# A change to a kernel

A Trainium2 kernel in Tile. Each change is traced through the code before it is run; then its result is given, and at the end why.

## The inputs

From the reference program:

~~~python
D_MODEL = 2048
BATCH = 1
SEQ = 256
DEPTH = 2
CHUNK = 64
Q_BLOCK = 128
MEM_LEN = 256
N_A_LAYERS = DEPTH // 2
N_B_LAYERS = DEPTH - N_A_LAYERS
MIX_WIDTH = D_MODEL
MEM_HEADS = 4
MEM_HEAD_DIM = D_MODEL // 16
MEM_WIDTH = MEM_HEADS * MEM_HEAD_DIM
TOK_WIDTH = MIX_WIDTH - MEM_WIDTH
LRU_WIDTH = TOK_WIDTH
LRU_BLOCKS = 12
LRU_BLOCK_DIM = LRU_WIDTH // LRU_BLOCKS
CONV_WIDTH = 4
LRU_C = 8.0
V_HEAD_DIM = 128
MLA_HEADS = TOK_WIDTH // V_HEAD_DIM
QK_NOPE_DIM = 128
QK_ROPE_DIM = 64
QK_HEAD_DIM = QK_NOPE_DIM + QK_ROPE_DIM
Q_LORA_RANK = 768
KV_LORA_RANK = 512
ROPE_THETA = 10000.0
A_IN_WIDTH = 2 * LRU_WIDTH + MEM_WIDTH
B_IN_WIDTH = Q_LORA_RANK + MEM_WIDTH
D_FF = 4 * D_MODEL
EPS = 1e-6
kernel_name = "yoco_rglru_mla_memory_trunk"
~~~

The reference program's inputs, by name, type and shape:

~~~text
x: float32 [1, 256, 2048]
mem: float32 [1, 256, 2048]
positions: int32 [1, 256]
g_mix_pre: float32 [2, 2048]
g_mix_post: float32 [2, 2048]
g_mlp_pre: float32 [2, 2048]
g_mlp_post: float32 [2, 2048]
g_mem: float32 [2, 2048]
w_mem_k: float32 [2, 2048, 512]
w_mem_v: float32 [2, 2048, 512]
w_o: float32 [2, 2048, 2048]
w_ff1: float32 [2, 2048, 8192]
w_ff2: float32 [2, 8192, 2048]
a_w_in: float32 [1, 2048, 3584]
a_conv_w: float32 [1, 4, 1536]
a_conv_b: float32 [1, 1536]
a_w_rgate: float32 [1, 12, 128, 128]
a_b_rgate: float32 [1, 1536]
a_w_igate: float32 [1, 12, 128, 128]
a_b_igate: float32 [1, 1536]
a_lambda: float32 [1, 1536]
b_w_in: float32 [1, 2048, 1280]
b_g_qa: float32 [1, 768]
b_w_qb: float32 [1, 768, 2304]
kv_g_in: float32 [2048]
kv_w_down: float32 [2048, 576]
kv_g_latent: float32 [512]
kv_w_up: float32 [512, 3072]
~~~

## The kernel

This version passes the check below. Parts that the changes do not touch are left out, as marked.

~~~python
import math
from collections import deque
from contextlib import ExitStack
import concourse.bass as bass
import concourse.tile as tile
from concourse import mybir
from concourse.masks import make_identity
from concourse._compat import with_exitstack
F32 = mybir.dt.float32
F32R = mybir.dt.float32r
I32 = mybir.dt.int32
AF = mybir.ActivationFunctionType
ALU = mybir.AluOpType
AX = mybir.AxisListType
P = 128
T = 256
NT = T // P
D = 2048
KD = D // P
EPS = 1e-6
LRU = 1536
NCH = LRU // P
# ... lines 23 to 26 left out
PARTS = [(0, 512), (512, 512), (1024, 512), (1536, 256), (1792, 256)]
# ... lines 28 to 30 left out
def split_const(x, pieces, bits):
    out = []
    for _ in range(pieces):
        m, e = math.frexp(x)
        top = math.ldexp(math.floor(math.ldexp(m, bits)), e - bits)
        out.append(top)
        x -= top
    out.append(x)
    return out
@with_exitstack
def trunk(ctx: ExitStack, tc: tile.TileContext, a: dict, out: bass.AP):
    nc = tc.nc
    cp = ctx.enter_context(tc.tile_pool(name="cp", bufs=1))
# ... lines 44 to 49 left out
    def enter(name, bufs=1):
        phase.close()
        return phase.enter_context(tc.tile_pool(name=name, bufs=bufs))
# ... lines 53 to 55 left out
    bg = deque()
    active = []
    def advance(e):
        want = next(e[0], 0)
        if want == 0:
            active.remove(e)
        else:
            e[1] = want
    def run(n):
        for e in [e for e in active if e[1] == n]:
# ... lines 66 to 68 left out
        if bg and bg[0] is None:
            if active:
                return
            bg.popleft()
        if bg:
            item = bg.popleft()
# ... lines 75 to 80 stand in the diff
            run(2)
    def aux():
        return ax.tile([P, 512], F32, name="aux", tag="aux")
    def small(n, name):
        return sp.tile([P, n], F32, name=name, tag=name, bufs=4)
    def sums(m, name):
        return sp.tile([P, NT, m], F32, name=name, tag=name, bufs=2)
    def scr(n, name):
        if n <= 256:
            return sp.tile([P, 256], F32, name=name, tag="s256", bufs=6)[:, :n]
        return sp.tile([P, 512], F32, name=name, tag="s512", bufs=5)[:, :n]
    def high(dst_hi, src, g=None):
        if g is None:
            nc.scalar.copy(out=dst_hi, in_=src)
        else:
            nc.scalar.activation(dst_hi, src, AF.Copy, scale=g)
    def low(dst_lo, dst_hi, src, g=None):
        if g is None:
            nc.vector.tensor_tensor(out=dst_lo, in0=src, in1=dst_hi.bitcast(F32), op=ALU.subtract)
        else:
            nc.vector.scalar_tensor_tensor(
                out=dst_lo, in0=src, scalar=g, in1=dst_hi.bitcast(F32), op0=ALU.mult, op1=ALU.subtract
            )
    class Gemm:
        def __init__(self, src, nk, n, kts=None, gain=None, single=0):
            self.src, self.nk, self.n, self.gain, self.groups, self.W = src, nk, n, gain, [], {}
            for kt in range(src.shape[0] // P) if kts is None else kts:
                last = self.groups[-1] if self.groups else None
                if last and len(last) < nk and last[-1] + 1 == kt and len(self.groups) > single:
                    last.append(kt)
                else:
                    self.groups.append([kt])
# ... lines 113 to 115 left out
    load_cap = 1 << 30
    def load():
        nonlocal n_loaded
        G, i = stream[n_loaded]
        ks, n = G.groups[i], G.n
        nk = len(ks)
        raw = wp.tile([P, 1024], F32, name="wraw", tag="wraw", bufs=RAW)[:, : nk * n]
        src = G.src[ks[0] * P : (ks[-1] + 1) * P, :].rearrange("(k p) n -> p k n", p=P)
        nc.sync.dma_start(out=raw.rearrange("p (k n) -> p k n", k=nk), in_=src)
        G.W[i] = raw
        n_loaded += 1
    def convert_high():
        nonlocal n_high
        G, i = stream[n_high]
        raw, ks, n = G.W[i], G.groups[i], G.n
        nk = len(ks)
        hi = wp.tile([P, 1024], F32R, name="whi", tag="whi", bufs=HELD)[:, : nk * n]
        if G.gain is None:
            high(hi, raw)
# ... lines 135 to 143 left out
        (raw, hi), ks, n = G.W[i], G.groups[i], G.n
# ... lines 145 to 163 left out
        return xp.tile([P, 4, 512], F32R, name="X", tag="X")
    def gemm(G, X, bcols=(), a=None, evac_b=None, evac_a=None, pre=None, after=None, halves=None):
# ... lines 166 to 171 left out
        def by_features(i):
            ks, hi, lo = G.W[i]
            for j, b in enumerate(bcols):
                for k, kt in enumerate(ks):
                    Xk = X[kt // 4][:, kt % 4, :]
                    first, last = (i, k) == (0, 0), (i, k) == (last_group, len(ks) - 1)
                    nc.tensor.matmul(psb[j], hi[:, k, b : b + P], Xk, start=first, stop=False)
                    nc.tensor.matmul(psb[j][:, 256:512], lo[:, k, b : b + P], Xk[:, 0:256], start=False, stop=last)
                if i == last_group:
                    evac_b(j, psb[j])
        def by_tokens(t, i):
            ks, hi, lo = G.W[i]
            for k, kt in enumerate(ks):
                Xk = X[kt // 4][:, kt % 4, :]
                xh, xl = Xk[:, t * P : (t + 1) * P], Xk[:, 256 + t * P : 256 + (t + 1) * P]
                first, last = (i, k) == (0, 0) and not (one_bank and t), (i, k) == (last_group, len(ks) - 1)
                kw = dict(skip_group_check=True) if one_bank else {}
                nc.tensor.matmul(psa[t], xh, a(hi[:, k, :]), start=first, stop=False, **kw)
                nc.tensor.matmul(psa[t], xh, a(lo[:, k, :]), start=False, stop=False, **kw)
                nc.tensor.matmul(psa[t], xl, a(hi[:, k, :]), start=False, stop=last, **kw)
                if last and not one_bank:
                    evac_a(t, psa[t])
                elif last and t:
                    for u in range(NT):
                        evac_a(u, psa[u])
        for i, ks in enumerate(groups):
# ... lines 198 to 200 left out
            if pre is not None:
                pre(ks[0])
            if a is not None and i == 0:
                na = a(G.W[0][1][:, 0, :]).free_size()
                one_bank = na <= 256 and halves is None
# ... lines 206 to 211 left out
            if a is not None:
                by_tokens(0, i)
                if halves is None:
                    by_tokens(1, i)
            if halves is None:
# ... lines 217 to 220 left out
        if halves is not None:
            for i in range(len(groups)):
                by_tokens(1, i)
                n_used += 1
                halves(i)
    def join(dst, ps, rows=None):
        c = sp.tile([P, T], F32, name="corr", tag="corr", bufs=4)
        nc.scalar.copy(out=c, in_=ps[:, 256:512])
        if rows is None:
            nc.vector.tensor_tensor(out=dst, in0=ps[:, 0:256], in1=c, op=ALU.add)
        else:
# ... lines 232 to 242 stand in the diff
        junk = sp.tile([P, 512], mybir.dt.bfloat16, name="junk", tag="junk", bufs=1)
        nc.scalar.activation(junk[:, :n], src, AF.Square, accum_out=dst)
    def rstd(dst, ss, n):
        m = dst.free_size()
        v = small(NT, "var")[:, :m]
        nc.vector.tensor_reduce(out=v, in_=ss, axis=AX.X, op=ALU.add)
        nc.vector.tensor_scalar(out=v, in0=v, scalar1=1.0 / n, scalar2=EPS, op0=ALU.mult, op1=ALU.add)
        nc.gpsimd.tensor_tensor(out=dst, in0=v, in1=neghalf[:, :m], op=ALU.pow)
    def turn(X, q, src, gain=None):
        kn = src[0].free_size() // P
        todo = []
        for k0 in range(0, kn, 2):
            ps = aux()
            for k in range(k0, k0 + 2):
                for t in range(NT):
                    c = (k - k0) * T + t * P
                    nc.tensor.transpose(ps[:, c : c + P], src[t][:, k * P : (k + 1) * P], ident)
            if gain is None:
                hi, lo = X[q][:, k0 : k0 + 2, 0:256], X[q][:, k0 : k0 + 2, 256:512]
                todo.append((hi, lo, ps.rearrange("p (k n) -> p k n", k=2), None))
                continue
            for k in range(k0, k0 + 2):
                c = (k - k0) * T
                todo.append((X[q][:, k, 0:256], X[q][:, k, 256:512], ps[:, c : c + T], gain(4 * q + k)))
        for hi, lo, ps, g in todo:
            high(hi, ps, g)
        yield 1
        for hi, lo, ps, g in todo:
            low(lo, hi, ps, g)
    def features(X, src, r, gain):
        n = src.shape[2]
        def one(q):
# ... lines 275 to 282 stand in the diff
    ident = cp.tile([P, P], F32, name="ident")
    make_identity(nc, ident)
    ones = cp.tile([P, P], F32, name="ones")
    nc.gpsimd.memset(ones, 1.0)
    neghalf = cp.tile([P, NT], F32, name="neghalf")
    nc.gpsimd.memset(neghalf, -0.5)
    def rows(srcs, n, name):
        st = scr(P, name + "_st")
# ... lines 291 to 297 stand in the diff
            nc.tensor.transpose(ps[:, :n], st[:n, :], ident[:n, :n])
            nc.vector.tensor_copy(out=pt, in_=ps[:, :n])
        return pt, finish
    by_layer = lambda name: a[name].rearrange("l (k p) -> (l k) p", p=P)
    pM, finish_M = rows([(32, by_layer("g_mem"))], 32, "pM")
    def other_rows():
        pB = rows([(32, by_layer("g_mix_pre")), (32, by_layer("g_mlp_pre")), (16, a["kv_g_in"].rearrange("(k p) -> k p", p=P))], 80, "pB")
        pA = rows(
            [(48, a["a_conv_w"].rearrange("l j (c p) -> (l j c) p", p=P))]
            + [(12, by_layer(name)) for name in ("a_conv_b", "a_b_rgate", "a_b_igate", "a_lambda")]
            + [(6, by_layer("b_g_qa")), (4, a["kv_g_latent"].rearrange("(c p) -> c p", p=P))],
            106, "pA",
        )
        return pB, pA
# ... lines 312 to 318 stand in the diff
        n_, z, u, s2, acc = (cp.tile([P, NCH], F32, name=f"sp{i}") for i in range(5))
        lam = pA[:, 84:96]
# ... lines 321 to 326 stand in the diff
        nc.vector.tensor_tensor(out=s2, in0=z, in1=z, op=ALU.mult)
        nc.vector.tensor_scalar(out=acc, in0=s2, scalar1=1.0 / 17, scalar2=1.0 / 15, op0=ALU.mult, op1=ALU.add)
# ... lines 329 to 338 stand in the diff
    rh_row = cp.tile([P, T], F32, name="rh_row")
    rh = [cp.tile([P, NT], F32, name=f"rh{i}") for i in range(2)]
    mkT = cp.tile([P, MH, T], F32, name="mkT")
    mv = cp.tile([P, NT, 512], F32, name="mv")
    qmT = cp.tile([P, MH, T], F32, name="qmT")
    mem_t = a["mem"].rearrange("b (t p) d -> p (b t) d", p=P)
    x_t = a["x"].rearrange("b (t p) d -> p (b t) d", p=P)
    out_t = out.rearrange("b (t p) d -> p (b t) d", p=P)
    def stats(dst, src):
        ss = sums(4, "ss")
        for t in range(NT):
            for q in range(4):
                sumsq(ss[:, t, q : q + 1], src[:, t, 512 * q : 512 * (q + 1)])
                if q % 2:
                    yield 1
        rstd(dst, ss, D)
    def mem_keys(l, X, **kw):
        def ev(j, ps):
            join(mkT[:, j, :], ps, rmem_row)
        gemm(K[l], X, bcols=(0, 128, 256, 384), evac_b=ev, **kw)
    def mem_values(l, X, **kw):
        def ev(t, ps):
            nc.scalar.activation(mv[:, t, :], ps, AF.Copy, scale=rmem[:, t : t + 1])
        gemm(V[l], X, a=lambda w: w, evac_a=ev, **kw)
    def softmax_rows(e, scores, parts, scale):
        n = len(parts)
        mx, sm, ri = small(n, "mx"), small(n, "sm"), small(n, "ri")
        for i, (lo, hi) in enumerate(parts):
            nc.vector.tensor_reduce(out=mx[:, i : i + 1], in_=scores[:, lo:hi], axis=AX.X, op=ALU.max)
        nc.vector.tensor_scalar(out=mx, in0=mx, scalar1=-scale, scalar2=None, op0=ALU.mult)
        yield 1
        for i, (lo, hi) in enumerate(parts):
            nc.scalar.activation(
                e[:, lo:hi], scores[:, lo:hi], AF.Exp, bias=mx[:, i : i + 1], scale=scale, accum_out=sm[:, i : i + 1]
# ... lines 373 to 377 left out
    def mem_head(hd, X):
        yield 2
        sc = aux()
# ... lines 381 to 384 left out
        e = scr(512, "e")
        yield from softmax_rows(e, sc, ((0, 256), (256, 512)), P**-0.5)
        yield 2
        pt = aux()
        for t in range(NT):
            for m in range(NT):
                nc.tensor.transpose(
                    pt[:, m * T + t * P : m * T + (t + 1) * P], e[:, t * T + m * P : t * T + (m + 1) * P], ident
                )
        ps = scr(512, "pt")
# ... lines 395 to 408 left out
    def mix_out(l, X, phase_name, halves=None, then=None):
        got = []
        ss = sums(len(PARTS), "ssp")
        firsts = iter(PARTS)
        def pre(kt):
            if kt == 8 and not got:
                if l == 1:
                    flush()
                yp = enter(phase_name)
                y = yp.tile([P, NT, D], F32, name="y", tag="y", bufs=1)
                got.extend((y, post_gain(a["g_mix_post"][l : l + 1, :], yp), yp))
        for q, (n0, n) in enumerate(PARTS):
            c = slice(n0, n0 + n)
            last = halves is not None and q == len(PARTS) - 1
            if q == 2 and then is not None:
                then()
            def ev(t, ps):
                y, g, _ = got
                sumsq(ss[:, t, q : q + 1], ps)
                def times_gain(q=q, c=c):
                    if q == 0:
                        yield 1
                    nc.vector.tensor_tensor(out=y[:, t, c], in0=ps, in1=g[:, c], op=ALU.mult)
                if q == 0:
                    bg.append(times_gain())
                else:
                    next(times_gain(), None)
                if last:
                    halves.evac(t, got[0], ss)
            gemm(WO[l][q], X, a=lambda w: w, evac_a=ev, pre=pre, halves=halves.after if last else None)
        return got[0], ss, got[2]
    def add(y, r, t, q):
        c = slice(512 * q, 512 * (q + 1))
        nc.vector.scalar_tensor_tensor(
            out=h[:, t, c], in0=y[:, t, c], scalar=r[:, t : t + 1], in1=h[:, t, c], op0=ALU.mult, op1=ALU.add
        )
    def residual(y, ss, gain, X):
        r = small(NT, "ry")
        def scale():
            rstd(r, ss, D)
            return
            yield
        def one(q):
            for t in range(NT):
                add(y, r, t, q)
            yield 2
            X.append(xtile())
            yield from turn(X, q, [h[:, t, 512 * q : 512 * (q + 1)] for t in range(NT)], gain)
        return [scale()] + [one(q) for q in range(4)]
    class Mixed:
        def __init__(self, gain, X):
            self.gain, self.X, self.r, self.ps = gain, X, small(NT, "ry"), {}
        def evac(self, t, y, ss):
            self.y = y
# ... lines 463 to 481 stand in the diff
                self.X.extend(xtile() for _ in range(4))
                convert_high()
                self.up(0, 0)
                self.up(0, 1)
                feed_low()
                self.up(0, 2)
                self.up(0, 3)
            elif i == 1:
                convert_high()
                self.turn(0, 0)
                self.high(0, 0)
            elif i == 2:
                convert_high()
# ... lines 495 to 507 stand in the diff
            self.turn(1, 1)
            self.high(1, 1)
            self.turn(0, 2)
            yield 1
            self.low(1, 1)
            self.up(1, 2)
            self.high(0, 2)
            yield 2
            self.turn(1, 2)
            self.high(1, 2)
            yield 1
            self.low(0, 2)
            self.low(1, 2)
            self.up(1, 3)
            yield 2
            self.turn(0, 3)
            self.high(0, 3)
            self.turn(1, 3)
            yield 1
            self.low(0, 3)
            self.high(1, 3)
            yield 1
            self.low(1, 3)
# ... lines 531 to 545 stand in the diff
                self.leave(0)
    def mlp(l, X, yp, halves=None, first=(), then=None):
        y = yp.tile([P, NT, D], F32, name="y", tag="y", bufs=1)
        g = post_gain(a["g_mlp_post"][l : l + 1, :], yp)
        ss = sums(len(PARTS), "ssp")
        ss4 = sums(4, "ss4")
        r2 = small(NT, "r2")
        rh = small(NT, "rhm")
# ... lines 554 to 561 stand in the diff
                F.append(xtile())
                def ev(j, ps, F=F[-1]):
                    s = scr(T, "fs")
                    join(s, ps)
                    def square():
                        nc.vector.scalar_tensor_tensor(out=s, in0=s, scalar=0.0, in1=s, op0=ALU.max, op1=ALU.mult)
                        nc.scalar.copy(out=F[:, j, 0:256], in_=s)
                        yield 1
                        nc.vector.tensor_tensor(
                            out=F[:, j, 256:512], in0=s, in1=F[:, j, 0:256].bitcast(F32), op=ALU.subtract
                        )
                    bg.append(square())
                gemm(UP[l][b][c], X, bcols=(0, 128, 256, 384), evac_b=ev)
            return F
        def down(b, F):
            final = b == NB - 1
            parts = PARTS if final and halves is None else BLOCKS
            sq = ss if parts is PARTS else ss4
            for q, (n0, n) in enumerate(parts):
                c = slice(n0, n0 + n)
                last = final and halves is not None and q == 3
                def ev(t, ps):
                    dst = y[:, t, c]
                    if b == 0:
                        nc.scalar.activation(dst, ps, AF.Copy, scale=r2[:, t : t + 1])
                    else:
                        nc.vector.scalar_tensor_tensor(
                            out=dst, in0=ps, scalar=r2[:, t : t + 1], in1=dst, op0=ALU.mult, op1=ALU.add
# ... lines 590 to 600 stand in the diff
        for b in range(NB):
            nxt = up(b + 1) if b + 1 < NB else None
            if nxt is None and then is not None:
                then()
            sq = down(b, F)
            F = nxt
        return y, sq
    mem_x = dp.tile([4, P, 4, 512], F32R, name="mem_x")
    def mem_again(X):
        for q in range(4):
            X.append(xtile())
            nc.gpsimd.dma_start(out=X[-1], in_=mem_x[q])
# ... lines 613 to 617 left out
    def plan_keys(l):
        K[l] = Gemm(a["w_mem_k"][l], 2, 512, gain=g_mem[l])
    def plan_values(l, **kw):
        V[l] = Gemm(a["w_mem_v"][l], 2, 512, gain=g_mem[l], **kw)
    def plan_out(l, kts):
        WO[l] = [Gemm(a["w_o"][l][:, n0 : n0 + n], 1024 // n, n, kts=kts) for n0, n in PARTS]
    def plan_mlp(l, narrow):
        w1, w2 = a["w_ff1"][l], a["w_ff2"][l]
        def up(b):
            UP[l][b] = [Gemm(w1[:, n0 : n0 + 512], 2, 512) for n0 in (b * 1024, b * 1024 + 512)]
        up(0)
        for b in range(NB):
            if b + 1 < NB:
                up(b + 1)
# ... lines 632 to 636 left out
    for g in range(3):
        WX.append(Gemm(wi[:, 512 * g : 512 * (g + 1)], 2, 512))
        WG.append(Gemm(wi[:, LRU + 512 * g : LRU + 512 * (g + 1)], 2, 512))
# ... lines 640 to 644 left out
    WC = [Gemm(wb[:, 384 * c : 384 * (c + 1)], 2, 384, gain=gain_of("mix1")) for c in range(2)]
    WL = [Gemm(a["kv_w_down"][:, 288 * c : 288 * (c + 1)], 3, 288, gain=gain_of("kv")) for c in range(2)]
    WQ.append(Gemm(wb[:, QR : QR + 512], 2, 512, gain=gain_of("mix1")))
    WQB, WKV = [], []
    for g in range(3):
        WQB.append(Gemm(a["b_w_qb"][0][:, 768 * g : 768 * (g + 1)], 1, 768))
# ... lines 651 to 662 stand in the diff
        XM.append(xtile())
        yield from turn(XM, q, chunks[q])
        nc.gpsimd.dma_start(out=mem_x[q], in_=XM[q])
# ... lines 666 to 707 stand in the diff
    convert_high()
# ... lines 709 to 722 stand in the diff
    late.update(mix1=g_mix[1], kv=g_kv)
    conv_w = lambda j, c: pA[:, 12 * j + c : 12 * j + c + 1]
    conv_b, b_r, b_i = col(pA, 48), col(pA, 60), col(pA, 72)
    g_qa, g_lat = col(pA, 96), col(pA, 102)
# ... lines 727 to 740 stand in the diff
        xi = lp.tile([P, 4, T], F32, name="xi", tag="xi", bufs=1)
        st = lp.tile([P, 4, T], F32, name="st", tag="st", bufs=1)
        av = lp.tile([P, 4, T], F32, name="av", tag="av", bufs=1)
        gw = lp.tile([P, 2, 4, P], F32, name="gw", tag="gw", bufs=1)
        nc.gpsimd.dma_start(out=gw[:, 0], in_=a["a_w_rgate"][0, 4 * g : 4 * g + 4].rearrange("c d e -> d c e"))
        nc.gpsimd.dma_start(out=gw[:, 1], in_=a["a_w_igate"][0, 4 * g : 4 * g + 4].rearrange("c d e -> d c e"))
        def ev_x(j, ps, g=g, th=th, xi=xi, av=av, gw=gw):
            c = 4 * g + j
            xb = lp.tile([P, T + 4], F32, name="xb", tag="xb", bufs=4)
            nc.vector.memset(xb[:, 0:4], 0.0)
            join(xb[:, 4:], ps)
            def conv():
                xc = lp.tile([P, T], F32, name="xc", tag="xc", bufs=3)
                nc.scalar.activation(xc, xb[:, 4:], AF.Identity, scale=conv_w(3, c), bias=conv_b(c))
                yield 1
                for w in (2, 1, 0):
                    nc.vector.scalar_tensor_tensor(
                        out=xc, in0=xb[:, w + 1 : w + 1 + T], scalar=conv_w(w, c), in1=xc, op0=ALU.mult, op1=ALU.add
                    )
                yield 2
                gp = aux()
# ... lines 762 to 781 stand in the diff
            def recur(j=j, th=th, xi=xi, st=st, av=av):
                nc.vector.scalar_tensor_tensor(
                    out=th[:, j, :], in0=av[:, j, :], scalar=1.0, in1=th[:, j, :], op0=ALU.add, op1=ALU.mult
                )
                nc.vector.scalar_tensor_tensor(
# ... lines 787 to 792 stand in the diff
                    out=xi[:, j, :], data0=th[:, j, :], data1=st[:, j, :], initial=0.0, op0=ALU.mult, op1=ALU.add
                )
            bg.append(recur())
        XO[g] = xo = []
        def ev_g(j, ps, xi=xi, xo=xo):
            ga = lp.tile([P, T], F32, name="ga", tag="ga", bufs=5)
            join(ga, ps)
            def gelu():
                if not xo:
                    xo.append(xtile())
                X = xo[0]
                w, s = scr(T, "gw_"), scr(T, "gs")
                c0 = math.sqrt(2.0 / math.pi)
                nc.scalar.activation(w, ga, AF.Square)
                yield 1
                nc.vector.scalar_tensor_tensor(
                    out=w, in0=w, scalar=1.0 / 0.044715, in1=ga, op0=ALU.add, op1=ALU.mult
                )
                nc.scalar.activation(s, w, AF.Tanh, scale=c0 * 0.044715)
# ... lines 812 to 818 stand in the diff
                nc.vector.tensor_tensor(out=X[:, j, 256:512], in0=w, in1=X[:, j, 0:256].bitcast(F32), op=ALU.subtract)
            bg.append(gelu())
        gemm(WG[g], XA, bcols=(0, 128, 256, 384), evac_b=ev_g)
    gemm(WQ[0], XA, bcols=(0, 128, 256, 384), evac_b=lambda j, ps: join(qmT[:, j, :], ps))
    flush()
    XO = [x[0] for x in XO[:3]] + [xtile()]
    for hd in range(0, MH, 2):
        bg.append((mem_head(hd, XO[3]), mem_head(hd + 1, XO[3])))
    cc = cp.tile([P, NT, 64], F32, name="cc")
    ss_ = cp.tile([P, NT, 64], F32, name="ss_")
    def rope_tables(pool):
        pos = pool.tile([P, NT], I32, name="pos")
        nc.gpsimd.dma_start(out=pos, in_=a["positions"].rearrange("b (t p) -> p (b t)", p=P))
        posf = pool.tile([P, NT], F32, name="posf")
        nc.vector.tensor_copy(out=posf, in_=pos)
        ang = pool.tile([P, NT, 32], F32, name="ang")
        for i in range(32):
            nc.gpsimd.memset(ang[:, :, i : i + 1], 10000.0 ** (-i / 32))
        err, m = (pool.tile([P, NT, 32], F32, name=n) for n in ("aerr", "am"))
        for t in range(NT):
            nc.vector.tensor_scalar_mul(ang[:, t, :], ang[:, t, :], posf[:, t : t + 1])
        nc.vector.memset(err, 0.0)
        def turns(period):
            nc.vector.tensor_scalar(out=m, in0=ang, scalar1=1.0 / period, scalar2=MAGIC, op0=ALU.mult, op1=ALU.add)
            nc.vector.tensor_scalar_add(m, m, -MAGIC)
        def take(dst, c):
            nc.vector.scalar_tensor_tensor(out=dst, in0=m, scalar=-c, in1=dst, op0=ALU.mult, op1=ALU.add)
        for k in (20, 10, 0):
            period = 2 * math.pi * 2.0**k
            c = split_const(period, 2, 12)
            turns(period)
# ... lines 850 to 855 stand in the diff
        for x in c:
# ... lines 857 to 867 stand in the diff
    y, ss, yp = mix_out(0, XO, "ya", then=lambda: mem_again(XM))
# ... lines 869 to 884 stand in the diff
    rq = cp.tile([P, NT], F32, name="rq")
    ssq = sums(2, "ssq")
    for c in range(2):
        def ev(t, ps):
            dst = cq[:, t, 384 * c : 384 * (c + 1)]
            nc.scalar.activation(dst, ps, AF.Copy, scale=rh[1][:, t : t + 1])
            sumsq(ssq[:, t, c : c + 1], dst)
# ... lines 892 to 897 stand in the diff
    for c in range(2):
        def ev(t, ps):
            nc.scalar.activation(ckv[:, t, 288 * c : 288 * (c + 1)], ps, AF.Copy, scale=rh[1][:, t : t + 1])
        gemm(WL[c], XB, a=lambda w: w, evac_a=ev)
    mask = cp.tile([P, 384], F32, name="mask")
# ... lines 903 to 905 left out
    def rope(dst, src, t, n):
        u, w = scr(256, "ru")[:, : n * 64], scr(256, "rw")[:, : n * 64]
        u, w = (x.rearrange("p (h c) -> p h c", c=64) for x in (u, w))
        c_, s_ = (x[:, t : t + 1, :].to_broadcast([P, n, 64]) for x in (cc, ss_))
        nc.vector.tensor_tensor(out=u, in0=src, in1=c_, op=ALU.mult)
        nc.vector.tensor_tensor(out=w, in0=src, in1=s_, op=ALU.mult)
        nc.vector.tensor_tensor(out=dst[:, :, 0:32], in0=u[:, :, 0:32], in1=w[:, :, 32:64], op=ALU.subtract)
        nc.vector.tensor_tensor(out=dst[:, :, 32:64], in0=u[:, :, 32:64], in1=w[:, :, 0:32], op=ALU.add)
    XL = []
    ssl = sums(1, "ssl")
# ... lines 916 to 921 stand in the diff
    kpT = cp.tile([P, 2, T], F32, name="kpT")
    def rope_key():
        for t in range(NT):
            rope(kpe[:, t, 0, 0:1, :], ckv[:, t : t + 1, KVR:], t, 1)
            nc.vector.tensor_copy(out=kpe[:, t, 1, 1, :], in_=kpe[:, t, 0, 0, :])
            yield 1 if t == 0 else 2
        ps = aux()
        for o in range(2):
            for t in range(NT):
                nc.tensor.transpose(
                    ps[:, o * T + t * P : o * T + (t + 1) * P], kpe[:, t, o].rearrange("p a c -> p (a c)"), ident
                )
        nc.vector.tensor_copy(out=kpT.rearrange("p a c -> p (a c)"), in_=ps)
    bg.append(rope_key())
    gemm(WQ[1], XB, bcols=(0, 128, 256, 384), evac_b=lambda j, ps: join(qmT[:, j, :], ps, rh_row))
    flush()
    XO = [None] * 4
    XO[3] = xtile()
    for hd in range(MH):
        bg.append(mem_head(hd, XO[3]))
    ap_ = enter("attn", 2)
    scale = 192**-0.5
    def head(j, X, qn, kn, v, qp):
        yield 2
        sc = aux()
        for lo, q, n in ((0, 0, P), (P, P, T)):
            dst = sc[:, lo : lo + n]
            nc.tensor.matmul(dst, qn[:, j, q : q + P], kn[:, j, 0:n], start=True, stop=False)
            nc.tensor.matmul(dst, qp[:, j // 2, q : q + P], kpT[:, j % 2, 0:n], start=False, stop=True)
        e = scr(512, "e")[:, 0:384]
        nc.vector.tensor_tensor(out=e, in0=sc[:, 0:384], in1=mask, op=ALU.add)
        yield 1
        yield from softmax_rows(e, e, ((0, P), (P, 384)), scale)
        yield 2
        pt = aux()
        for i in range(3):
            nc.tensor.transpose(pt[:, i * P : (i + 1) * P], e[:, i * P : (i + 1) * P], ident)
        ps = scr(512, "pt")[:, 0:384]
        nc.scalar.copy(out=ps, in_=pt[:, 0:384])
        yield 2
        o = aux()[:, 0:T]
        nc.tensor.matmul(o, v[:, 0, j * P : (j + 1) * P], ps[:, 0:T], start=True, stop=False)
        nc.tensor.matmul(o[:, P:T], v[:, 1, j * P : (j + 1) * P], ps[:, T:384], start=False, stop=True)
        high(X[:, j, 0:256], o)
        yield 1
        low(X[:, j, 256:512], X[:, j, 0:256], o)
    for g in range(3):
# ... lines 969 to 973 left out
        def ev_qa(t, ps, qr=qr):
# ... lines 975 to 980 left out
        def turn_q(qr=qr, qp=qp):
# ... lines 982 to 984 left out
            ps = aux()
            for i in range(2):
                for t in range(NT):
                    nc.tensor.transpose(
                        ps[:, i * T + t * P : i * T + (t + 1) * P],
                        qr[:, t, 2 * i : 2 * i + 2, :].rearrange("p a c -> p (a c)"), ident,
                    )
            nc.scalar.copy(out=qp.rearrange("p a c -> p (a c)"), in_=ps)
        bg.append(turn_q())
# ... lines 994 to 999 left out
                a=lambda w: w.rearrange("p (h c) -> p h c", c=256)[:, :, 128:256], evac_a=ev_v,
            )
        XO[g] = xtile()
        heads = [head(j, XO[g], qn, kn, v, qp) for j in range(4)]
        bg.extend(heads if g < 2 else [tuple(heads[:2]), tuple(heads[2:])])
# ... lines 1005 to 1011 stand in the diff
    "a_lambda", "b_w_in", "b_g_qa", "b_w_qb", "kv_g_in", "kv_w_down", "kv_g_latent", "kv_w_up",
]
def kernel(**inputs):
    import numpy as np
    import concourse.bacc as bacc
    from concourse.bass_utils import run_bass_kernel_spmd as run
# ... lines 1018 to 1023 left out
    out = nc.dram_tensor("out_0_dram", (1, T, D), F32, kind="ExternalOutput").ap()
# ... lines 1025 to 1028 left out
~~~

## The check

Each version is built for the chip and then run in the instruction-level simulator with its race detector on. The run must end, and the outputs must be finite and agree with the reference within bounds. A version can fail by a data race, a semaphore race, a deadlock, NaN or inf, wrong values, a read of memory that it has not written, or a refusal by the build. The simulator fills memory that was never written with NaN and refuses most reads of bytes that still belong to an earlier tile. Tile gives a tile its slot at its first write; tiles of one tag take their slots in the order in which the code first writes them, while other ready work may be reordered; a deadlock over slots is found when the kernel is built. The race detector takes semaphore waits and drains, with what follows from them, as order. Queue order serves between TensorE's matmuls and transposes, except in the row-tile case below; on another engine it does not order a compute instruction's write after an earlier compute instruction's read, whatever the distance. It also counts as data races, when nothing orders them, two engines on one PSUM bank and 32-partition quadrant, reads included; two matmuls from different row tiles of one tiling mode into one bank and quadrant; and two Pool instructions in which different Q7 cores both read or both write the same 16 partitions, the cores being counted from each operand's start partition. A wait on an engine's compute instruction covers its earlier compute instructions. Most reads of SBUF or PSUM bytes last written under another tensor's name are refused, padding included.

## Change 1, to the kernel above

~~~diff
--- before.py
+++ after.py
@@ -75,6 +75,9 @@
             for g in item if isinstance(item, tuple) else (item,):
                 active.append([g, 1])
                 advance(active[-1])
+    def wait():
+        return
+        yield
     def flush():
         while bg or active:
             run(1)
@@ -232,11 +235,13 @@
             nc.vector.tensor_tensor(out=c, in0=ps[:, 0:256], in1=c, op=ALU.add)
             nc.vector.tensor_tensor(out=dst, in0=c, in1=rows, op=ALU.mult)
     def as_row(dst, r):
+        diag = scr(T, "diag")
+        for t in range(NT):
+            nc.vector.tensor_scalar_mul(diag[:, t * P : (t + 1) * P], ident, r[:, t : t + 1])
+        yield 2
         ps = aux()
         for t in range(NT):
-            diag = scr(P, "diag")
-            nc.vector.tensor_scalar_mul(diag, ident, r[:, t : t + 1])
-            nc.tensor.matmul(ps[:, t * P : (t + 1) * P], ones, diag, start=True, stop=True)
+            nc.tensor.matmul(ps[:, t * P : (t + 1) * P], ones, diag[:, t * P : (t + 1) * P], start=True, stop=True)
         nc.vector.tensor_copy(out=dst, in_=ps[:, 0:T])
     def sumsq(dst, src):
         n = src.free_size()
@@ -275,8 +280,10 @@
             c = slice(512 * q, min(n, 512 * (q + 1)))
             hn = [scr(c.stop - c.start, "hn") for _ in range(NT)]
             for t in range(NT):
-                nc.vector.tensor_scalar_mul(hn[t], src[:, t, c], r[:, t : t + 1])
-            yield 2
+                (nc.vector if n < D else nc.gpsimd).tensor_scalar_mul(hn[t], src[:, t, c], r[:, t : t + 1])
+            yield 1 if n == D else 2
+            if n == D:
+                yield 2
             X.append(xtile())
             yield from turn(X, q, hn, gain)
         return [one(q) for q in range((n + 511) // 512)]
@@ -291,7 +298,7 @@
         pt = cp.tile([P, n], F32, name=name)
         r = 0
         for m, src in srcs:
-            nc.scalar.dma_start(out=st[r : r + m, :], in_=src)
+            nc.gpsimd.dma_start(out=st[r : r + m, :], in_=src)
             r += m
         def finish():
             ps = aux()
@@ -312,7 +319,8 @@
     def col(tile_, base):
         return lambda k: tile_[:, base + k : base + k + 1]
     g_mem = [col(pM, 0), col(pM, 16)]
-    mlam = cp.tile([P, NCH], F32, name="mlam")
+    mlam, hlam, nlam = (cp.tile([P, NCH], F32, name=n) for n in ("mlam", "hlam", "nlam"))
+    hb = cp.tile([P, 2 * NCH], F32, name="hb")
     def lru_rate(pA):
         base = cp.tile([P, NCH], F32, name="ebase")
         nc.gpsimd.memset(base, math.e)
@@ -321,6 +329,8 @@
         nc.vector.tensor_scalar(out=n_, in0=lam, scalar1=-1.0, scalar2=None, op0=ALU.mult)
         nc.vector.tensor_tensor(out=u, in0=lam, in1=n_, op=ALU.min)
         nc.gpsimd.tensor_tensor(out=z, in0=base, in1=u, op=ALU.pow)
+        yield 1
+        yield 1
         nc.vector.tensor_scalar_add(u, z, 2.0)
         nc.vector.reciprocal(out=u, in_=u)
         nc.vector.tensor_tensor(out=z, in0=z, in1=u, op=ALU.mult)
@@ -329,10 +339,15 @@
         for d in (13, 11, 9, 7, 5, 3, 1):
             nc.vector.tensor_tensor(out=acc, in0=acc, in1=s2, op=ALU.mult)
             nc.vector.tensor_scalar_add(acc, acc, 1.0 / d)
+            if d in (9, 3):
+                yield 1
         nc.vector.tensor_tensor(out=acc, in0=acc, in1=z, op=ALU.mult)
         nc.vector.tensor_scalar(out=n_, in0=n_, scalar1=0.0, scalar2=4.0, op0=ALU.max, op1=ALU.mult)
         nc.vector.tensor_scalar(out=acc, in0=acc, scalar1=8.0, scalar2=None, op0=ALU.mult)
         nc.vector.tensor_tensor(out=mlam, in0=acc, in1=n_, op=ALU.add)
+        nc.vector.tensor_scalar(out=hlam, in0=mlam, scalar1=0.5, scalar2=None, op0=ALU.mult)
+        nc.vector.tensor_scalar(out=nlam, in0=mlam, scalar1=-1.0, scalar2=None, op0=ALU.mult)
+        nc.vector.tensor_scalar(out=hb, in0=pA[:, 60:84], scalar1=0.5, scalar2=None, op0=ALU.mult)
     h = cp.tile([P, NT, D], F32, name="h")
     rmem = cp.tile([P, NT], F32, name="rmem")
     rmem_row = cp.tile([P, T], F32, name="rmem_row")
@@ -463,19 +478,21 @@
             rstd(self.r[:, t : t + 1], ss[:, t, :], D)
         def up(self, t, q):
             add(self.y, self.r, t, q)
-        def turn(self, t, q):
-            ps = self.ps[t, q] = aux()
+        def turn(self, t, q, halves=False):
+            ps = self.ps[t, q] = [aux()] * 4
             for k in range(4):
-                nc.tensor.transpose(ps[:, k * P : (k + 1) * P], h[:, t, 512 * q + k * P : 512 * q + (k + 1) * P], ident)
-        def high(self, t, q):
-            for k in range(4):
-                high(self.X[q][:, k, t * P : (t + 1) * P], self.ps[t, q][:, k * P : (k + 1) * P], self.gain(4 * q + k))
-        def low(self, t, q):
-            for k in range(4):
+                if halves and k == 2:
+                    ps[2:] = [aux()] * 2
+                nc.tensor.transpose(ps[k][:, k * P : (k + 1) * P], h[:, t, 512 * q + k * P : 512 * q + (k + 1) * P], ident)
+        def high(self, t, q, ks=range(4)):
+            for k in ks:
+                high(self.X[q][:, k, t * P : (t + 1) * P], self.ps[t, q][k][:, k * P : (k + 1) * P], self.gain(4 * q + k))
+        def low(self, t, q, ks=range(4)):
+            for k in ks:
                 c = slice(t * P, (t + 1) * P)
                 low(
                     self.X[q][:, k, 256 + t * P : 256 + (t + 1) * P], self.X[q][:, k, c],
-                    self.ps[t, q][:, k * P : (k + 1) * P], self.gain(4 * q + k),
+                    self.ps[t, q][k][:, k * P : (k + 1) * P], self.gain(4 * q + k),
                 )
         def after(self, i):
             if i == 0:
@@ -495,13 +512,15 @@
                 self.turn(0, 1)
                 self.low(0, 0)
             else:
+                self.up(1, 0)
+                self.turn(1, 0, True)
+                self.high(1, 0, (0, 1))
+                self.low(1, 0, (0, 1))
+                self.high(1, 0, (2, 3))
                 convert_low()
-                self.up(1, 0)
-                self.turn(1, 0)
-                self.high(1, 0)
+                self.low(1, 0, (2, 3))
+                self.high(0, 1)
                 self.up(1, 1)
-                self.low(1, 0)
-                self.high(0, 1)
         def rest(self):
             self.low(0, 1)
             yield 2
@@ -531,15 +550,18 @@
     class Ended:
         def __init__(self):
             self.r = small(NT, "ry")
-        def evac(self, t, y, ss):
-            self.y = y
+        def evac(self, t, y, ss, tail):
+            self.y, self.tail = y, tail
             rstd(self.r[:, t : t + 1], ss[:, t, :], D)
             if t == 1:
                 self.leave(1)
         def leave(self, t):
             for q in range(4):
-                add(self.y, self.r, t, q)
                 c = slice(512 * q, 512 * (q + 1))
+                src = self.y[:, t, c] if q < 3 else self.tail
+                nc.vector.scalar_tensor_tensor(
+                    out=h[:, t, c], in0=src, scalar=self.r[:, t : t + 1], in1=h[:, t, c], op0=ALU.mult, op1=ALU.add
+                )
                 (nc.sync if q % 2 == 0 else nc.scalar).dma_start(out=out_t[:, t, c], in_=h[:, t, c])
         def after(self, i):
             if i == 0:
@@ -554,8 +576,8 @@
         def scale():
             yield from stats(rh, h)
             nc.vector.tensor_tensor(out=r2, in0=rh, in1=rh, op=ALU.mult)
+        bg.append(scale())
         bg.extend(first)
-        bg.append(scale())
         def up(b):
             F = []
             for c in range(2):
@@ -590,11 +612,12 @@
                         )
                     if final:
                         sumsq(sq[:, t, q : q + 1], dst)
+                        to = scr(512, "yg") if last else dst
                         (nc.vector if n < 512 or last else nc.gpsimd).tensor_tensor(
-                            out=dst, in0=dst, in1=g[:, c], op=ALU.mult
+                            out=to, in0=dst, in1=g[:, c], op=ALU.mult
                         )
                     if last:
-                        halves.evac(t, y, sq)
+                        halves.evac(t, y, sq, to)
                 gemm(DOWN[l][b][q], F, a=lambda w: w, evac_a=ev, halves=halves.after if last else None)
             return sq
         F = up(0)
@@ -651,12 +674,12 @@
         WKV.append([Gemm(a["kv_w_up"][:, n0 : n0 + 512], 2, 512) for n0 in (1024 * g, 1024 * g + 512)])
     plan_out(1, [*range(12, 16), *range(12)])
     plan_mlp(1, False)
-    lp = enter("lru", 2)
+    mp = enter("mem")
     XM, XA = [], []
     ssm = sums(4, "ss")
     chunks = {}
     def fetch(q):
-        chunks[q] = [scr(512, "mtok") for _ in range(NT)]
+        chunks[q] = [mp.tile([P, 512], F32, name=f"mtok{q}{t}") for t in range(NT)]
         for t in range(NT):
             nc.sync.dma_start(out=chunks[q][t], in_=mem_t[:, t, 512 * q : 512 * (q + 1)])
     def mem_turn(q):
@@ -666,42 +689,50 @@
     def mem_sums(q):
         for t in range(NT):
             sumsq(ssm[:, t, q : q + 1], chunks[q][t])
+        return
+        yield
     def more(q):
         yield 2
         yield from mem_turn(q)
-        mem_sums(q)
-        if q == 1:
-            fetch(3)
-    def whole_mem():
+    def scale_mem():
         rstd(rmem, ssm, D)
-        yield 1
-        yield 2
-        as_row(rmem_row, rmem)
+        return
+        yield
     def x_load(i):
         t, c = i // 2, 1024 * (i % 2)
         nc.sync.dma_start(out=h[:, t, c : c + 1024], in_=x_t[:, t, c : c + 1024])
     def after(i):
-        nonlocal load_cap
-        load_cap = {0: 5, 1: 6, 2: 8, 3: 9, 4: 10, 5: 11, 6: 12}.get(i, 1 << 30)
-        if i == 1:
+        if i == 0:
+            bg.append(mem_sums(0))
+        elif i == 1:
             bg.append(more(2))
+        elif i == 2:
+            finish_B()
+            finish_A()
+            bg.append(mem_sums(1))
+            x_load(0)
         elif i == 3:
+            active.append([lru_rate(pA), 1])
             bg.append(more(3))
-            x_load(0)
+            x_load(1)
         elif i == 4:
-            x_load(1)
+            bg.append(mem_sums(2))
+            x_load(2)
         elif i == 5:
-            x_load(2)
-            bg.append(whole_mem())
+            bg.append(mem_sums(3))
+            x_load(3)
         elif i == 6:
-            x_load(3)
+            bg.append(scale_mem())
     fetch(0)
     load()
     load()
     load()
-    (pB, finish_B), (pA, finish_A) = other_rows()
     fetch(1)
     load()
+    load()
+    fetch(2)
+    fetch(3)
+    (pB, finish_B), (pA, finish_A) = other_rows()
     finish_M()
     for _ in mem_turn(0):
         pass
@@ -709,14 +740,8 @@
     convert_low()
     convert_high()
     convert_low()
-    mem_sums(0)
-    fetch(2)
-    load_cap = 4
     bg.append(more(1))
     mem_values(0, XM, after=after)
-    load_cap = 1 << 30
-    finish_B()
-    finish_A()
     g_mix = [col(pB, 0), col(pB, 16)]
     g_mlp = [col(pB, 32), col(pB, 48)]
     g_kv = col(pB, 64)
@@ -727,14 +752,10 @@
     bg.append(stats(rh[0], h))
     bg.append(None)
     bg.extend(features(XA, h, rh[0], g_mix[0]))
-    m2lam = cp.tile([P, NCH], F32, name="m2lam")
-    def rate():
-        lru_rate(pA)
-        nc.vector.tensor_scalar(out=m2lam, in0=mlam, scalar1=-2.0, scalar2=None, op0=ALU.mult)
-        return
-        yield
+    active.append([as_row(rmem_row, rmem), 1])
     mem_keys(0, XM)
-    bg.append(rate())
+    flush()
+    lp = enter("lru", 2)
     XO = [None] * 4
     for g in range(3):
         th = lp.tile([P, 4, T], F32, name="th", tag="th", bufs=1)
@@ -762,20 +783,24 @@
                 nc.tensor.matmul(gp[:, 0:T], gw[:, 0, j, :], xc, start=True, stop=True)
                 nc.tensor.matmul(gp[:, T : 2 * T], gw[:, 1, j, :], xc, start=True, stop=True)
                 ig = scr(T, "ig")
-                nc.scalar.activation(av[:, j, :], gp[:, 0:T], AF.Sigmoid, bias=b_r(c))
-                nc.scalar.activation(ig, gp[:, T : 2 * T], AF.Sigmoid, bias=b_i(c))
-                nc.scalar.activation(th[:, j, :], av[:, j, :], AF.Tanh, scale=mlam[:, c : c + 1])
+                nc.scalar.activation(av[:, j, :], gp[:, 0:T], AF.Tanh, bias=hb[:, c : c + 1], scale=0.5)
+                nc.scalar.activation(ig, gp[:, T : 2 * T], AF.Tanh, bias=hb[:, NCH + c : NCH + c + 1], scale=0.5)
+                nc.scalar.activation(
+                    th[:, j, :], av[:, j, :], AF.Tanh, scale=hlam[:, c : c + 1], bias=hlam[:, c : c + 1]
+                )
+                nc.scalar.activation(
+                    av[:, j, :], av[:, j, :], AF.Exp, scale=nlam[:, c : c + 1], bias=nlam[:, c : c + 1]
+                )
                 yield 1
-                nc.gpsimd.tensor_tensor(out=xi[:, j, :], in0=ig, in1=xc, op=ALU.mult)
+                nc.vector.scalar_tensor_tensor(
+                    out=xi[:, j, :], in0=ig, scalar=1.0, in1=xc, op0=ALU.add, op1=ALU.mult
+                )
             bg.append(conv())
         gemm(WX[g], XA, bcols=(0, 128, 256, 384), evac_b=ev_x)
         bg.append(None)
-        def root(g=g, st=st, th=th, av=av):
-            for j in range(4):
-                c = 4 * g + j
-                nc.scalar.activation(av[:, j, :], av[:, j, :], AF.Exp, scale=m2lam[:, c : c + 1])
+        def root(st=st, th=th):
+            nc.scalar.activation(st, th, AF.Sqrt)
             yield 1
-            nc.scalar.activation(st, th, AF.Sqrt)
         bg.append(root())
         bg.append(None)
         for j in range(4):
@@ -787,6 +812,7 @@
                     out=st[:, j, :], in0=av[:, j, :], scalar=1.0, in1=st[:, j, :], op0=ALU.add, op1=ALU.mult
                 )
                 nc.scalar.activation(th[:, j, :], th[:, j, :], AF.Copy, bias=1.0, scale=-1.0)
+                yield 1
                 nc.gpsimd.tensor_tensor(out=st[:, j, :], in0=st[:, j, :], in1=xi[:, j, :], op=ALU.mult)
                 yield 1
                 nc.vector.tensor_tensor_scan(
@@ -812,7 +838,7 @@
                 yield 1
                 nc.vector.scalar_tensor_tensor(out=s, in0=s, scalar=1.0, in1=ga, op0=ALU.add, op1=ALU.mult)
                 nc.vector.scalar_tensor_tensor(
-                    out=w, in0=s, scalar=0.5, in1=xi[:, j, :], op0=ALU.mult, op1=ALU.mult
+                    out=w, in0=s, scalar=0.25, in1=xi[:, j, :], op0=ALU.mult, op1=ALU.mult
                 )
                 nc.scalar.copy(out=X[:, j, 0:256], in_=w)
                 yield 1
@@ -850,6 +876,7 @@
             take(ang, c[0])
             take(ang, c[1])
             take(err, c[2])
+            yield 1
         nc.vector.tensor_tensor(out=ang, in0=ang, in1=err, op=ALU.add)
         c = split_const(2 * math.pi, 2, 12)
         turns(2 * math.pi)
@@ -857,11 +884,14 @@
             take(ang, x)
         lim = 3.1415925
         nc.vector.tensor_scalar(out=ang, in0=ang, scalar1=lim, scalar2=-lim, op0=ALU.min, op1=ALU.max)
+        yield 1
         for o in (0, 32):
             nc.scalar.activation(ss_[:, :, o : o + 32], ang, AF.Sin)
+        yield 1
         nc.vector.tensor_scalar(out=m, in0=ang, scalar1=-1.0, scalar2=None, op0=ALU.mult)
         nc.vector.tensor_tensor(out=ang, in0=ang, in1=m, op=ALU.max)
         nc.vector.tensor_scalar(out=ang, in0=ang, scalar1=-1.0, scalar2=math.pi / 2, op0=ALU.mult, op1=ALU.add)
+        yield 1
         for o in (0, 32):
             nc.scalar.activation(cc[:, :, o : o + 32], ang, AF.Sin)
     XM, XF = [], []
@@ -869,16 +899,15 @@
     bg.extend(residual(y, ss, g_mlp[0], XF))
     mem_keys(1, XM)
     flush()
-    rope_tables(yp)
     XM2, XB = [], []
-    y, ss = mlp(0, XF, yp, then=lambda: mem_again(XM2))
+    y, ss = mlp(0, XF, yp, first=[rope_tables(yp)], then=lambda: mem_again(XM2))
     bg.extend(residual(y, ss, None, XB))
     mem_values(1, XM2)
     flush()
     def whole():
         yield from stats(rh[1], h)
-        yield 2
-        as_row(rh_row, rh[1])
+        yield 1
+        yield from as_row(rh_row, rh[1])
     bg.append(whole())
     lat_ = enter("lat")
     cq = lat_.tile([P, NT, QR], F32, name="cq")
@@ -892,6 +921,7 @@
         gemm(WC[c], XB, a=lambda w: w, evac_a=ev)
     rstd(rq, ssq, QR)
     XC = []
+    bg.append(wait())
     bg.extend(features(XC, cq, rq, g_qa))
     ckv = lat_.tile([P, NT, KVR + 64], F32, name="ckv")
     rl = cp.tile([P, NT], F32, name="rl")
@@ -916,6 +946,7 @@
     for t in range(NT):
         sumsq(ssl[:, t, :], ckv[:, t, 0:KVR])
     rstd(rl, ssl, KVR)
+    bg.append(wait())
     bg.extend(features(XL, ckv[:, :, 0:KVR], rl, g_lat))
     kpe = lat_.tile([P, NT, 2, 2, 64], F32, name="kpe")
     nc.vector.memset(kpe, 0.0)
@@ -1005,7 +1036,8 @@
     XF = []
     mixed = Mixed(g_mlp[1], XF)
     y, ss, yp = mix_out(1, XO, "yb", mixed)
-    mlp(1, XF, yp, Ended(), first=[mixed.rest()])
+    bg.append(mixed.rest())
+    mlp(1, XF, yp, Ended())
 _INS = [
     "x", "mem", "positions", "g_mix_pre", "g_mix_post", "g_mlp_pre", "g_mlp_post", "g_mem", "w_mem_k", "w_mem_v",
     "w_o", "w_ff1", "w_ff2", "a_w_in", "a_conv_w", "a_conv_b", "a_w_rgate", "a_b_rgate", "a_w_igate", "a_b_igate",
~~~

### Trace

1. The hunks in order.
- `wait()` is an empty generator.
- `as_row` becomes a generator with one 256-column `diag` (tag s256).
- `features` multiplies on Pool for n == D, with one more yield.
- `rows` issues its loads from gpsimd.
- New cp tiles are `hlam`, `nlam` (12 columns each) and `hb` (24); `lru_rate` becomes a generator.
- `Mixed.turn/high/low` gain a two-aux form, and the `else` branch is reordered.
- `Ended` takes `tail`; the mlp order of `first` and `scale` is swapped; the last quarter goes to `yg` (s512).
- Memory chunks move to pool "mem", and sums, loads and rates are rescheduled through `after`. `load_cap` changes go.
- `as_row` for memory moves to mem_keys, then a flush, then pool "lru".
- The LRU gates use Tanh. `root` loses Exp, `recur` gains a yield, and 0.5 becomes 0.25.
- `rope_tables` becomes a generator run inside mlp 0. `whole` uses `yield from`, two `wait()` items are queued, and `rest` is queued before mlp 1.

2. `wait()`: `advance` calls `next(e[0], 0)`, gets 0 and removes the entry it has just appended. It only consumes one queue turn.

3. `as_row`: are all callers updated? The printed callers are `yield from as_row(rh_row, rh[1])` and `active.append([as_row(rmem_row, rmem), 1])`. The entry has e[1] = 1, so the first run(1) writes both diag halves and run(2) does the matmuls and the copy. `mem_keys` has 16/2 = 8 groups, and `evac_b` fires at i = 7, after several runs. So `rmem_row` is written before `join(..., rmem_row)` reads it. The two matmuls have start=True on disjoint columns of one bank, and neither accumulates later. Closed.

4. `features` with n = 2048: Pool reads h and r and writes `hn`, all in SBUF, so the ban on Pool touching PSUM is not met. Operands start at partition 0, so each core keeps its own 16 partitions. Slots: q's two `hn` tiles are written at run g and read at run(2) of g+1. q+1 takes two at g+1, and q+2 takes two at g+2, after q's transposes are in the program. At most four are live before that point and s512 has 5; the sixth write waits only for q's transposes, which stand earlier. No cycle. `rh[0]` is complete because `None` stands between `stats` and `features`.

5. `rows` on gpsimd: the `st` tiles for M, B and A take three of six s256 slots. All rows (32, 80, 106) are loaded before the transposes. `finish_B` and `finish_A` run in `after(2)`; gains `g_mix` and the others are formed later. Before `after(2)` no printed code in this phase takes s256. Closed.

6. `lru_rate(pA)` is appended at i = 3, after `finish_A` at i = 2. It has four yields of 1. `hb` reads pA 60:84, which is `b_r` (60) and `b_i` (72), 24 columns, equal to 2*NCH. It is finished before the `flush()` before `lp`, and so before any conv. `m2lam` has no remaining printed reader.

7. Memory schedule. Are XM[1..3] present in time? `more(1)` is queued before the gemm: pop in group 0, turn at run(2), low in group 1; kt 4 is first used at i = 2 with 8 groups. `more(2)`, queued at i = 1, pops in group 2 and its low is in group 3; kt 8 is used at i = 4. `more(3)`, queued at i = 3, pops in group 4 and its low is in group 5; kt 12 is used at i = 6. Extra `single` groups only postpone the uses. The queue has one `mem_sums` between each pair, popped in groups 1, 3, 5 and 6, so none delays a `more`.

8. Is `rmem` written before `ev` reads it in `mem_values`? `scale_mem` is queued at i = 6 and pops in the next group's run(1). The evacuation is in by_tokens of the last group. With 8 groups this needs run(1) to stand before by_tokens in group 7; with a `single` argument there are more groups and it is safe anyway. The lines placing run(1), and the call that passes `single`, are left out. The old version wrote `rmem` one group earlier. This stays the one open point. `mem_sums(3)` pops in group 6, ahead of it, so `ssm` is complete when `rstd` runs.

9. Loads. Five `load()` calls precede the first conversion. If RAW were 4, the fifth would wait for group 0's raw, released by conversions that need pM (gpsimd queue) and not `fetch(2)` or `fetch(3)`. There is no cycle. `mtok{q}{t}` are eight distinct tiles of 2 KiB, 16 KiB in all, in a pool closed after the flush, when all sums and transposes have been emitted. Pool "lru" overlays it, and each of its tiles is written before it is read.

10. `Mixed`: `ps = [aux()] * 4` and `ps[2:] = [aux()] * 2` mutate the list stored in `self.ps`. k = 0, 1 go to columns 0:256 of the first tile, and k = 2, 3 to 256:512 of the second; reads use the same tile and columns. Live auxes at i = 3 are (0,1), (1,0)a and (1,0)b. Could a shortage deadlock? The aux count is left out. With a free pool of two, b would take a's slot after `high` and `low` of (0, 1), which need nothing later. Two engines reading half a while TensorE writes half b use different banks, since live PSUM tiles do not share one. `r[:, 1]` comes from evac(1), which precedes `halves(3)`.

11. `Ended`: is `self.tail` the wrong half when `leave(0)` runs? by_tokens(0, i) ends with evac(0), tail = half 0. Then by_tokens(1, 0) and `after(0)` run `leave(0)`; evac(1) sets the tail only at the last of four groups. So it is correct. With halves, parts are BLOCKS of 512, so `to` has `dst`'s shape. `sumsq` reads `dst` before the gain, and `to` exists whenever `last` holds, since last implies final. `Mixed.evac` keeps three arguments, and its own caller passes three.

12. LRU algebra. sigmoid(x) = (1 + tanh(x/2))/2, with scale 0.5 and bias `hb` = b/2. tanh(mlam·r) = tanh(hlam·t + hlam). exp(-2·mlam·r) = exp(nlam·t + nlam). The Exp overwrites `av` in place after `th` has read the gate; Tile tracks that WAR. xi = (t+1)·xc is twice the old value, the scan is linear with initial 0, and 0.25 halves the product. For t ≥ -1 the argument of `th` is not negative, so Sqrt gets no negative. The bias is [P,1], which ScalarE accepts as a pointer operand.

13. Slots with bufs=1 in lru: recur j now scans two runs after its pop. gelu j pops four turns after recur j and reads `xi` two runs later, after the scan. conv of g+1 is queued behind the gelus, and its `xi` write is in its third segment. So the reads of g precede the writes of g+1 in the program. `root` keeps a yield and the `None` gate.

14. `rope_tables(yp)` in mlp 0: queue order is `scale`, `rope`, then the squares. `r2` is needed only in `down(0)`, after up(0) and up(1), 32 groups. The squares are delayed by one turn; each needs one s256 slot and four are pending of six. The flush after `mem_values(1, XM2)` completes `cc` and `ss_` before `rope` reads them, and `yp` is still open then. `whole` yields as before, so `rh[1]` is written well ahead of `WC`'s evacuation. In mlp 1 `rest` still precedes `scale`.

15. Weighing. Nothing followed to a failure. The riskiest new access is the read of `rmem` in `mem_values`' evacuation, with `scale_mem` queued only at i == 6. The line that would close it is the placement of run(1) in the gemm loop or a `single` count, both unseen. Next is the third live aux, closed by the uses in step 10. The forecast is a pass, with a smaller chance of an unwritten read or a slot cycle.

Verdict before the run: it passes the check (chance of passing: 80 in 100).

### Result

The version passed the check. It also gave the right result on a Trainium2 chip.

## Why change 1 passed

A near version read memory that it had not written, or went out of bounds:

~~~text
RuntimeError: Attempt to read data for sbuf tensor rmem_row_95 (id: 17) accessed memory that's uninitialized
~~~

From that version to this one:

~~~diff
--- before.py
+++ after.py
@@ -753,5 +753,5 @@
     bg.append(None)
     bg.extend(features(XA, h, rh[0], g_mix[0]))
-    bg.append(as_row(rmem_row, rmem))
+    active.append([as_row(rmem_row, rmem), 1])
     mem_keys(0, XM)
     flush()
~~~

The place where the near version failed is `rmem_row`. In `mem_keys(0, XM)`, which has 16/2 = 8 groups, every `join(mkT[:, j, :], ps, rmem_row)` reads it at the last group, so at i = 7.

The near version queued `bg.append(as_row(rmem_row, rmem))` behind `stats`, a `None` and four `features` items. `stats` yields four times, and `None` holds the queue while anything is active. With one pop per group (the calling lines are left out, so likely), `stats` starts in group 0 and ends in group 4, `features` pop in groups 4 to 7, and `as_row` would come only after group 7, in the `flush()`. The joins were then written ahead of the row's first write. Its message names that tile: `rmem_row_95` "accessed memory that's uninitialized".

This version writes `active.append([as_row(rmem_row, rmem), 1])`. That entry skips the queue and its gate: the next `run(1)` builds `diag`, the following `run(2)` does the matmuls and the copy, well before group 7.

The rule comes from the code's queue and the message: a row must be written earlier in the program than its readers. Tile orders accesses as they are written and does not supply a missing earlier write.

The trace in hindsight. The forecast was right. Step 3 decided it: the entry with e[1] = 1 runs at the first run(1), and the read is at i = 7. It did not count the queue that the entry bypasses.
Step 13 is false: "`xi` write is in its third segment". `conv` yields 1, 2 and 1 before that write, so it is the fourth; the order it argued for still holds.
Step 14 is false: "`whole` yields as before". `yield 2` became `yield 1`, and `as_row` adds its own `yield 2`. Its "The squares are delayed by one turn" does not hold either, at one pop per group: the first squares are queued at group 7 of the first `UP` gemm, when `scale` and `rope_tables` have already left the queue.
Steps 8 and 10 rested on left-out lines (where run(1) stands, the `single` count, the aux count). Step 14's "four are pending of six" was a guess. The pass settles the doubts about `rmem` and the third aux tile for this schedule. Step 15 ranked `rmem` above `rmem_row`, the row that the near run found.

To carry over. When a write moves into a generator on a background queue, count the items and `None` gates ahead of it, with their yields, against the group at which its first reader is emitted.
